# A change to a kernel

A Trainium2 kernel in Tile. Each change is traced through the code before it is run; then its result is given, and at the end why.

## The inputs

From the reference program:

~~~python
D_MODEL = 1024
BATCH = 1
SEQ = 512
DEPTH = 1
CHUNK = 64
D_MIX = D_MODEL
D_RNN = D_MIX // 2
RNN_BLOCKS = 8
RNN_BLOCK = D_RNN // RNN_BLOCKS
CONV_WIDTH = 4
RG_C = 8.0
N_HEADS = 8
HEAD_DIM = 64
D_ATTN = N_HEADS * HEAD_DIM
IDX_HEADS = 8
IDX_DIM = 64
TOPK_KEYS_MAX = 256
Q_BLOCK = 128
N_EXPERTS = 32
TOPK_EXPERTS = 4
D_FF = D_MODEL
SWIGLU_ALPHA = 1.702
SWIGLU_LIMIT = 7.0
MOE_BLOCK = 256
EPS = 1e-6
IN_SPLITS = [D_RNN, D_RNN, D_ATTN, D_ATTN, D_ATTN, IDX_HEADS * IDX_DIM, IDX_DIM, IDX_HEADS]
D_IN = sum(IN_SPLITS)
kernel_name = "hybrid_rglru_dsa_moe_adaln"
_drawn_inputs = setup_inputs
def setup_inputs(seed: int = 0) -> dict:
    key = jax.random.key(seed)
    ks = jax.random.split(key, 26)
    f32 = jnp.float32
    L = DEPTH
    def nrm(k, shape, scale):
        return jax.random.normal(k, shape, f32) * scale
    a_c = jax.random.uniform(ks[12], (L, D_RNN), f32, 0.81, 0.998)
    sig = a_c ** (1.0 / RG_C)
    return {
        "x": nrm(ks[0], (BATCH, SEQ, D_MODEL), 1.0),
        "c": nrm(ks[1], (BATCH, D_MODEL), 1.0),
        "w_ada": nrm(ks[2], (L, D_MODEL, 6 * D_MODEL), 0.5 * D_MODEL ** -0.5),
        "b_ada": nrm(ks[3], (L, 6 * D_MODEL), 0.02),
        "norm1_g": 1.0 + nrm(ks[4], (L, D_MODEL), 0.02),
        "w_in": nrm(ks[5], (L, D_MODEL, D_IN), D_MODEL ** -0.5),
        "conv_w": nrm(ks[6], (L, CONV_WIDTH, D_RNN), CONV_WIDTH ** -0.5),
        "conv_b": nrm(ks[7], (L, D_RNN), 0.02),
        "w_rg_a": nrm(ks[8], (L, RNN_BLOCKS, RNN_BLOCK, RNN_BLOCK), RNN_BLOCK ** -0.5),
        "b_rg_a": nrm(ks[9], (L, D_RNN), 0.02),
        "w_rg_x": nrm(ks[10], (L, RNN_BLOCKS, RNN_BLOCK, RNN_BLOCK), RNN_BLOCK ** -0.5),
        "b_rg_x": nrm(ks[11], (L, D_RNN), 0.02),
        "lru_lambda": jnp.log(sig) - jnp.log1p(-sig),
        "q_norm_g": 1.0 + nrm(ks[13], (L, HEAD_DIM), 0.02),
        "k_norm_g": 1.0 + nrm(ks[14], (L, HEAD_DIM), 0.02),
        "kidx_norm_g": 1.0 + nrm(ks[15], (L, IDX_DIM), 0.02),
        "rg_out_g": 1.0 + nrm(ks[16], (L, D_RNN), 0.02),
        "attn_out_g": 1.0 + nrm(ks[17], (L, D_ATTN), 0.02),
        "w_out": nrm(ks[18], (L, D_MIX, D_MODEL), D_MIX ** -0.5),
        "norm2_g": 1.0 + nrm(ks[19], (L, D_MODEL), 0.02),
        "w_router": nrm(ks[20], (L, D_MODEL, N_EXPERTS), D_MODEL ** -0.5),
        "b_router": nrm(ks[21], (L, N_EXPERTS), 0.01),
        "w1": nrm(ks[22], (L, N_EXPERTS, D_MODEL, 2 * D_FF), D_MODEL ** -0.5),
        "b1": nrm(ks[23], (L, N_EXPERTS, 2 * D_FF), 0.02),
        "w2": nrm(ks[24], (L, N_EXPERTS, D_FF, D_MODEL), D_FF ** -0.5),
        "b2": nrm(ks[25], (L, N_EXPERTS, D_MODEL), 0.02),
    }
def setup_inputs(seed=0):
    import zlib
    import numpy as np
    out = dict(_drawn_inputs(seed))
    spreads = {}
    factors = {'norm1_g': 3.487,
     'conv_b': 3.69,
     'b_rg_a': 8.0,
     'b_rg_x': 8.0,
     'q_norm_g': 8.0,
     'k_norm_g': 8.0,
     'kidx_norm_g': 4.812,
     'rg_out_g': 8.0,
     'attn_out_g': 8.0,
     'norm2_g': 3.954,
     'b_router': 7.618,
     'b1': 8.0,
     'b2': 43.744}
    for name, (base, spread) in spreads.items():
        noise = np.random.default_rng([zlib.crc32(name.encode()), seed]).standard_normal(out[name].shape)
        drawn = base * np.exp(spread * noise) if base else spread * noise
        out[name] = __import__('jax').numpy.asarray(drawn.astype(out[name].dtype))
    for name, factor in factors.items():
        out[name] = (out[name] * factor).astype(out[name].dtype)
    return out
~~~

## The kernel

This version passes the check below. Parts that the changes do not touch are left out, as marked.

~~~python
from contextlib import ExitStack
from functools import partial
import concourse.bass as bass
import concourse.tile as tile
from concourse import mybir
from concourse._compat import with_exitstack
F32 = mybir.dt.float32
F32R = mybir.dt.float32r
BF = mybir.dt.bfloat16
I32 = mybir.dt.int32
AF = mybir.ActivationFunctionType
OP = mybir.AluOpType
AX = mybir.AxisListType
PSUM = bass.MemoryType.PSUM
DRAM = bass.MemoryType.DRAM
S, D, H, HD, E, FF = 512, 1024, 8, 64, 32, 1024
NT = S // 128
KD = D // 128
EPS = 1e-6
NEG = -1.0e30
GONE = -3.0e38
LIMIT = 7.0
GLU_MAX = 6.9999532
CAP = 128
ARENA = 191
SLOT = 16
MAGIC = float(0x5F1FFFF9)
def at(ap, off, dims):
    return bass.AP(tensor=ap.tensor, offset=ap.offset + off, ap=dims)
@with_exitstack
def layer(ctx, tc, x, c, w_ada, b_ada, norm1_g, w_in, conv_w, conv_b, w_rg_a, b_rg_a, w_rg_x, b_rg_x,
# ... lines 32 to 34 left out
    V, A, T, G = nc.vector, nc.scalar, nc.tensor, nc.gpsimd
    dbg = dbg or {}
    def dump(name, t):
        if name in dbg:
            nc.gpsimd.dma_start(dbg[name], t)
    const = ctx.enter_context(tc.tile_pool(name="const", bufs=1))
    dram = ctx.enter_context(tc.tile_pool(name="dram", bufs=1, space=DRAM))
    psp = ctx.enter_context(tc.tile_pool(name="psp", bufs=1, space=PSUM))
    base = (nc.sbuf_usable_end - ARENA * 1024) // 1024 * 1024
    views = {}
    h2_d = dram.tile([S, D], F32, name="h2_d")
    mod_d = dram.tile([4, D], F32, name="mod_d")
    out_rows = out[0]
    bk = [psp.tile([128, 512], F32, name=f"bank{i}") for i in range(8)]
    turn = {}
    def bank(*which):
        n = turn[which] = turn.get(which, -1) + 1
        return bk[which[n % len(which)]]
    def mem(kb, *shape, dt=F32):
        n = 1
        for d in shape:
            n *= d
        key = (kb, n, dt)
        if key not in views:
            assert kb * 1024 % 32 == 0 and kb * 1024 + n * (2 if dt == BF else 4) <= nc.sbuf_usable_end - base
            views[key] = nc.alloc_sbuf_tensor_at(f"mem{len(views)}", [128, n], dt, offset=base + int(kb * 1024)).ap()
        v = views[key]
        if len(shape) > 1:
            names = "abcd"[:len(shape)]
            v = v.rearrange(f"p ({' '.join(names)}) -> p {' '.join(names)}", **dict(zip(names, shape)))
        return v
    def pair(kb, blocks, n, per, src):
        step = per * n / 256
        raw = [mem(kb + step * j, per, n) for j in range(blocks // per)]
        for j, t in enumerate(raw):
            src(t, slice(j * per, j * per + per))
        return raw, [mem(kb + step * j, per, n, dt=F32R) for j in range(blocks // per)]
    R = [SLOT * i for i in range(7)]
    hh, hl = mem(R[5], KD, S, dt=F32R), mem(R[6], KD, S, dt=F32R)
    qiT = mem(R[3], H, S, dt=F32R)
    zq, zk = mem(R[3], NT, 512), mem(R[3] + 8, NT, 512)
    yR, yB = mem(R[4], 4, S), mem(R[4] + 8, NT, 512)
    zv = mem(112, NT, 512)
    kiwi = mem(120, NT, HD + H)
    whi_at = (121.125, 131.375)
    wrt, cs32 = mem(139.375, KD, E), mem(140.375, KD, 32)
    xn = mem(141.625, NT, D)
    xr_gx = mem(141.625, 8, S + 3)
    xrp, gx = xr_gx[:, 0:4, :], xr_gx[:, 4:8, 0:S]
    kih, kil = mem(157.75, S, dt=F32R), mem(159.75, S, dt=F32R)
    kds = mem(161.75, S)
    rls = [mem(165.75 + 2 * j, S) for j in range(2)]
    masks = mem(169.75, 1280)
    mask = [masks[:, 64 * i * (i + 1):64 * (i + 1) * (i + 2)] for i in range(NT)]
    kh = mem(141.625, H, S, dt=F32R)
    kl = mem(161.75, 4, S, dt=F32R)
    qT = mem(174.75, H, S, dt=F32R)
    Ps = [mem(121.125 + 2 * j, S) for j in range(4)]
    PTs = [mem(129.125 + 2 * j, 4, 128) for j in range(4)]
    part = mem(R[6], NT, D)
    g1r = mem(157.75, D)
    A2r, sh2r = [mem(140.5 + 4 * j, D) for j in range(2)]
    sqB = mem(137.125, 512)
    jp = mem(187, 128, dt=I32)
    G.iota(jp, pattern=[[1, 128]], base=0, channel_multiplier=-1)
    ident = const.tile([128, 128], F32)
    V.tensor_scalar(ident, jp, 0.0, None, op0=OP.is_equal)
    later = const.tile([128, 128], BF)
    V.tensor_scalar(later, jp, 0.0, None, op0=OP.is_gt)
    onesb = const.tile([128, 128], BF)
    V.memset(onesb, 1.0)
    ones = const.tile([128, 32], F32)
    V.memset(ones, 1.0)
    slots = const.tile([128, 128], BF)
    G.iota(slots, pattern=[[1, 128]], base=0, channel_multiplier=0, allow_small_or_imprecise_dtypes=True)
    tok = const.tile([128, NT], F32)
    G.iota(tok, pattern=[[128, NT]], base=0, channel_multiplier=1, allow_small_or_imprecise_dtypes=True)
    fold = const.tile([128, E], F32)
    V.tensor_add(fold, ident[:, 0:32], ident[:, 32:64])
    V.tensor_add(fold, fold, ident[:, 64:96])
    V.tensor_add(fold, fold, ident[:, 96:128])
    def rstd_of(ss, n, name, t=None):
        if t is None:
            t = const.tile([128, 3, ss.shape[-1]], F32, name=name, tag=name, bufs=2)
        v, y, q = t[:, 0], t[:, 1], t[:, 2]
        V.tensor_scalar(v, ss, 1.0 / n, EPS, op0=OP.mult, op1=OP.add)
        yi = y.bitcast(I32)
        V.tensor_scalar(yi, v.bitcast(I32), 1, None, op0=OP.logical_shift_right)
        V.tensor_scalar(yi, yi, -1.0, MAGIC, op0=OP.mult, op1=OP.add)
        for a, b in ((0.703952253, 0.703952253 * 2.38924456), (0.5, 1.5), (0.5, 1.5)):
            V.scalar_tensor_tensor(q, y, -a, v, op0=OP.mult, op1=OP.mult)
            V.tensor_mul(q, q, y)
            V.scalar_tensor_tensor(y, q, b, y, op0=OP.add, op1=OP.mult)
        return y
    def hilo(hi, lo, src, sub=None):
        A.copy(hi, src)
        (sub or V).tensor_sub(lo, src, hi)
    def mm3(p, ah, al, bh, bl, k, n):
        T.matmul(p, ah, bh, start=(k == 0), stop=False)
        T.matmul(p, al, bh, start=False, stop=False)
        T.matmul(p, ah, bl, start=False, stop=(k == n - 1))
    for i in range(NT):
        nc.sync.dma_start(xn[:, i], x[0, i * 128:(i + 1) * 128, :])
    cc = const.tile([128, KD], F32)
# ... lines 139 to 142 left out
    def load_ada(v, k, n):
        t = ada[2 * (1 - v) + k // 4]
        nc.sync.dma_start(t[:, k % 4:k % 4 + n], wa_v[:, k:k + n, v * D:(v + 1) * D])
# ... lines 146 to 159 left out
    def load_vki(t, ks):
        nc.sync.dma_start(t[:, :, 0:256], wi_v[:, ks, 2304:2560])
        nc.sync.dma_start(t[:, :, 256:328], wi_v[:, ks, 3072:3144])
    def load_in(kb, c0, n=512):
        return pair(kb, KD, n, 2, lambda t, ks: nc.sync.dma_start(t, wi_v[:, ks, c0:c0 + n]))
    def part_of(t, a, b):
        return [v[:, :, a:b] for v in t[0]], [v[:, :, a:b] for v in t[1]]
    ss = const.tile([128, NT], F32)
    for i in range(NT):
        A.activation(mem(R[0] + 4 * i, D), xn[:, i, :], AF.Square, accum_out=ss[:, i:i + 1])
    for k in range(4, 8):
        load_ada(0, k, 1)
    w_vki = pair(R[2], KD, 328, 2, load_vki)
    w_qi = load_in(R[0], 2560)
    w_xr = load_in(R[1], 0)
    rs1 = rstd_of(ss, D, "rs1")
    for i in range(NT):
        V.tensor_scalar(xn[:, i, :], xn[:, i, :], rs1[:, i:i + 1], None, op0=OP.mult)
    xT = [mem(112 + 2 * k, S) for k in range(4)] + [mem(131.375 + 2 * k, S) for k in range(4)]
    for k in range(KD):
        p = bank(2, 3)
        for i in range(NT):
            T.transpose(p[:, i * 128:(i + 1) * 128], xn[:, i, k * 128:(k + 1) * 128], ident)
        (A.copy if k % 2 else V.tensor_copy)(xT[k], p)
    svt = const.tile([128, 67], F32)
    p0 = bank(7)
    T.transpose(p0[:, :67], sv, ident[:67, :67])
    V.tensor_copy(svt, p0[:, :67])
    bcols = svt[:, 43:67].rearrange("p (v k) -> p v k", v=3)
    cs = const.tile([128, KD], F32)
    A.activation(cs, cc, AF.Tanh, scale=0.5)
    V.scalar_tensor_tensor(cs, cs, 1.0, cc, op0=OP.add, op1=OP.mult)
    V.tensor_scalar(cs32, cs[:, :, None].to_broadcast([128, KD, 32]), 0.5, None, op0=OP.mult)
    pa = bank(6)
    for v in range(2):
# ... lines 195 to 201 left out
    for j in range(4):
        T.transpose(pt[:, j, :], ada1[:, j * 128:(j + 1) * 128], ident)
    A1 = const.tile([128, KD], F32)
    B1 = const.tile([128, KD], F32)
    for o, b, m in ((A1, 0, 0), (B1, 1, 64)):
        V.tensor_add(o.rearrange("p (g j) -> p g j", g=2), pt[:, :, m:m + 64:32].rearrange("p j g -> p g j"),
                     bcols[:, b, :].rearrange("p (g j) -> p g j", g=2))
    V.scalar_tensor_tensor(A1, A1, 1.0, bcols[:, 2, :], op0=OP.add, op1=OP.mult)
    for k in range(KD):
        h = mem(176.75 + 2 * (k % 4), S)
        (G if k % 2 else V).tensor_scalar(h, xT[k], A1[:, k:k + 1], B1[:, k:k + 1], op0=OP.mult, op1=OP.add)
        A.activation(hh[:, k, :], xT[k], AF.Identity, scale=A1[:, k:k + 1], bias=B1[:, k:k + 1])
        V.tensor_sub(hl[:, k, :], h, hh[:, k, :])
    V.tensor_scalar(svt[:, 20:28], svt[:, 20:28], 0.5, None, op0=OP.mult)
# ... lines 216 to 219 left out
    grg = lambda b: svt[:, 32 + b:33 + b]
    gat = lambda b: svt[:, 36 + b:37 + b]
    gq, gk, gki = svt[:, 40:41], svt[:, 41:42], svt[:, 42:43]
    coef = const.tile([128, 4], F32)
    A.activation(coef, svt[:, 28:32], AF.Exp, scale=-1.0)
    A.activation(coef, coef, AF.Ln, bias=1.0)
    V.tensor_scalar(coef, coef, -4.0, None, op0=OP.mult)
    npiece = [0]
    def split_in(raw, low, sub=None):
        npiece[0] += 1
        hi = mem(whi_at[(npiece[0] + 1) % 2], KD, raw[0].shape[2], dt=F32R)
        for q in range(4):
            hilo(hi[:, 2 * q:2 * q + 2], low[q], raw[q], sub)
        return hi, lambda k: low[k // 2][:, k % 2]
    def tok_piece(t, evac, sub=None):
        n = t[0][0].shape[2]
        hi, lo = split_in(*t, sub)
        for i in range(NT):
            p = bank(0, 1)
            sl = slice(i * 128, (i + 1) * 128)
            for k in range(KD):
                mm3(p[:, :n], hh[:, k, sl], hl[:, k, sl], hi[:, k, :], lo(k), k, KD)
            evac(i, p)
    def ch_piece(t, evac, b0, sub=None):
        hi, lo = split_in(*t, sub)
        for b in range(2):
            p = bank(0, 1)
            sl = slice(b * 128, (b + 1) * 128)
            for k in range(KD):
                mm3(p, hi[:, k, sl], lo(k)[:, sl], hh[:, k, :], hl[:, k, :], k, KD)
            evac(b0 + b, p)
    def halves(piece, t, evac, sub=None):
        for a in range(2):
            piece(part_of(t, 256 * a, 256 * a + 256), *evac(a), sub)
    def ev_vki(i, p):
        A.copy(zv[:, i, 256:512], p[:, 0:256])
        A.copy(kiwi[:, i, :], p[:, 256:328])
    def ev_tok(z, c0):
        return lambda i, p: A.copy(z[:, i, c0:c0 + 256], p[:, :256])
    def ev_qi(b, p):
        a, o = 2 * b, 2 * b + 1
        A.copy(qiT[0:64, a, :], p[0:64])
        V.tensor_sub(qiT[64:128, a, :], p[0:64], qiT[0:64, a, :])
        A.copy(qiT[64:128, o, :], p[64:128])
        V.tensor_sub(qiT[0:64, o, :], p[64:128], qiT[64:128, o, :])
    def ev_xr(b, p):
        A.copy(xrp[:, b, 3:], p)
    def ev_xg(b, p):
        A.copy(gx[:, b, :], p)
    hi, lo = split_in(*w_vki)
    ps = [bk[j] for j in (0, 1, 4, 5)]
# ... lines 271 to 282 left out
    ssk = const.tile([128, NT], F32)
# ... lines 284 to 291 left out
    A.activation(kih, p, AF.Copy, scale=gki)
    V.scalar_tensor_tensor(kil, p, gki, kih, op0=OP.mult, op1=OP.subtract)
    wis = const.tile([128, NT, H], F32)
    V.tensor_scalar(wis, kiwi[:, :, HD:], float(8 ** -0.5), None, op0=OP.mult)
    rl_n = [0]
    def scores(i):
        n = 128 * (i + 1)
        sc = mask[i]
        for h in range(H):
            p = bank(2, 3)
            q = qiT[:, h, i * 128:(i + 1) * 128]
            T.matmul(p[:, :n], q, kih[:, :n], start=True, stop=False)
            T.matmul(p[:, :n], q, kil[:, :n], start=False, stop=True)
            rl_n[0] += 1
            rl = rls[rl_n[0] % 2]
            A.activation(rl[:, :n], p[:, :n], AF.Relu, scale=float(HD ** -0.5))
            if h == 0:
                V.tensor_scalar(sc[:, :n], rl[:, :n], wis[:, i, 0:1], None, op0=OP.mult)
            else:
                V.scalar_tensor_tensor(sc[:, :n], rl[:, :n], wis[:, i, h:h + 1], sc[:, :n], op0=OP.mult, op1=OP.add)
        V.memset(sc[0:64, n - 64:n], NEG)
    m8s = [[const.tile([128, 8], F32, name=f"m8{i}{j}") for j in range(2)] for i in range(1, NT)]
    def select(i, r):
        sc, m8 = mask[i], m8s[i - 1][r % 2]
        V.max(m8, sc)
        V.match_replace(sc, m8, sc, GONE)
        if r == 15:
            V.tensor_scalar(sc, sc, 0.5 * GONE, NEG, op0=OP.is_gt, op1=OP.mult)
    V.memset(mask[0], 0.0)
    V.memset(mask[0][0:64, 64:128], NEG)
    bd = mem(R[4] + 8, 2, 4, 128)
    def load_bd():
        G.memset(bd, 0.0)
        for g, w in enumerate((w_rg_a, w_rg_x)):
            for s in range(2):
                nc.sync.dma_start(bd[s * 64:(s + 1) * 64, g, :, s * 64:(s + 1) * 64],
                                    w[0, s::2].rearrange("b i j -> i b j"))
    rg_u, rg_m = mem(174.75, 4, S), mem(182.75, 4, S)
    def rg_in(b):
        u, m, a = rg_u[:, b], rg_m[:, b], xrp[:, b, 3:]
        A.activation(u, xrp[:, b, 0:S], AF.Identity, scale=cw(0, b), bias=cb(b))
        for j in range(1, 4):
            V.scalar_tensor_tensor(u, xrp[:, b, j:j + S], cw(j, b), u, op0=OP.mult, op1=OP.add)
        pr, pi = bank(4, 5), bank(4, 5)
        T.matmul(pr, bd[:, 0, b, :], u, start=True, stop=True)
        T.matmul(pi, bd[:, 1, b, :], u, start=True, stop=True)
        A.activation(m, pr, AF.Tanh, scale=0.5, bias=bra(b))
        A.activation(pi, pi, AF.Tanh, scale=0.5, bias=brx(b))
        V.scalar_tensor_tensor(u, pi, 1.0, u, op0=OP.add, op1=OP.mult)
        A.activation(a, m, AF.Exp, scale=coef[:, b:b + 1], bias=coef[:, b:b + 1])
        A.activation(m, m, AF.Tanh, scale=coef[:, b:b + 1], bias=coef[:, b:b + 1])
        A.activation(pr, a, AF.Square)
        V.scalar_tensor_tensor(m, pr, 1.0, m, op0=OP.add, op1=OP.mult)
    def rg_out():
        A.activation(rg_m, rg_m, AF.Sqrt, scale=-0.25)
        A.activation(gx, gx, AF.Gelu_apprx_tanh)
        for b in range(4):
            G.tensor_mul(rg_u[:, b], rg_u[:, b], rg_m[:, b])
            V.tensor_tensor_scan(yR[:, b], xrp[:, b, 3:], rg_u[:, b], 0.0, OP.mult, OP.add)
            G.tensor_mul(yR[:, b], gx[:, b], yR[:, b])
    nld = [0]
    ats = (174.75, 182.75), (R[3], R[3] + 8, 157.75)
    def modulate(st):
# ... lines 355 to 369 left out
        if st == 0:
            V.scalar_tensor_tensor(rowf[64:128, :], rowf[64:128, :], 1.0, n2row[64:128, :], op0=OP.add, op1=OP.mult)
        nc.sync.dma_start(mod_d[2 * st:2 * st + 2, :].rearrange("v (h n) -> (v h) n", h=2), rowf[0:128:32, :])
    for i in range(1, NT):
# ... lines 374 to 387 left out
    brt = const.tile([128, E], F32)
    nc.scalar.dma_start(brt, at(b_router, 0, [[0, 128], [1, E]]))
    nc.scalar.dma_start(wrt, w_router[0].rearrange("(p k) e -> p k e", k=KD))
    b1t = const.tile([96, 2 * FF], BF)
# ... lines 392 to 394 left out
    b1o = b1f[0:96].rearrange("p (f two) -> p f two", two=2)[:, :, 1]
    G.tensor_scalar(b1o, b1o, 1.0, None, op0=OP.add)
    G.tensor_copy(b1t, b1f[0:96])
    for j in range(1, 3):
        for q in range(j, 3):
            c = slice(32 * q, 32 * q + 32)
            G.tensor_sub(b1f[c], b1f[c], b1t[c])
            G.tensor_copy(b1t[c], b1f[c])
    w_v = load_in(R[1], 2048, 256)
    dump("gx", gx)
    dump("xr", xrp)
    dump("yR", yR)
    def norm_heads(z, name, kb, tmp):
        sa = const.tile([128, NT * H], F32, name="sa" + name)
        for i in range(NT):
            sq = tmp[i % 2].rearrange("p (h d) -> p h d", h=H)
            A.activation(sq, z[:, i].rearrange("p (h d) -> p h d", h=H), AF.Square)
            V.reduce_sum(sa[:, i * H:(i + 1) * H], sq, axis=AX.X)
        return rstd_of(sa, HD, name, mem(kb, 3, NT * H)).rearrange("p (i h) -> p i h", i=NT)
    def prep_k(pr, r):
        k2 = mem(R[4] + 8 + 4 * (pr % 2), NT, 2, 2, HD)
        for i in range(NT):
            z = zk[:, i, pr * 128:(pr + 1) * 128].rearrange("p (h d) -> p h d", h=2)
            V.tensor_mul(k2[:, i], z[:, :, None, :].to_broadcast([128, 2, 2, HD]),
                         r[:, i, 2 * pr:2 * pr + 2, None, None].to_broadcast([128, 2, 2, HD]))
        for s in range(2):
            a = slice(64 * s, 64 * s + 64)
            p = bank(4, 5)
            for i in range(NT):
                T.transpose(p[:, i * 128:(i + 1) * 128], k2[:, i, s].rearrange("p a d -> p (a d)"), ident)
            A.activation(kh[:, 2 * pr + s, :], p, AF.Copy, scale=gk)
            V.scalar_tensor_tensor(kl[a, pr, :], p[a], gk[a], kh[a, 2 * pr + s, :], op0=OP.mult, op1=OP.subtract)
    def prep_q(pr):
        p = bank(4, 5)
        for i in range(NT):
            T.transpose(p[:, i * 128:(i + 1) * 128], zq[:, i, pr * 128:(pr + 1) * 128], ident)
        for s in range(2):
            a, b = slice(64 * s, 64 * s + 64), slice(64 - 64 * s, 128 - 64 * s)
            h = 2 * pr + s
            A.activation(qT[a, h, :], p[a], AF.Copy, scale=gq[a])
            V.scalar_tensor_tensor(qT[b, h, :], p[a], gq[a], qT[a, h, :], op0=OP.mult, op1=OP.subtract)
    def rows_of(t, v):
        nc.sync.dma_start(t, at(mod_d, v * D, [[0, 128], [1, D]]))
    def split_out(a, kb, g):
        raw, low = wo[a]
        hi = mem(kb, 4, D, dt=F32R)
        for b in range(4):
            G.tensor_mul(raw[b][:, 0], raw[b][:, 0], g1r)
            A.activation(hi[:, b], raw[b][:, 0], AF.Copy, scale=g(b))
            V.scalar_tensor_tensor(low[b][:, 0], raw[b][:, 0], g(b), hi[:, b], op0=OP.mult, op1=OP.subtract)
        return hi, [v[:, 0] for v in low]
    ssA = const.tile([128, NT], F32)
    mh, ml = mem(R[3] + 8, 4, S, dt=F32R), mem(R[4], 4, S, dt=F32R)
    def rg_half():
        p = bank(7)
        sq = mem(R[4] + 8, 4, S)
        for b in range(4):
            A.activation(sq[:, b], yR[:, b], AF.Square)
            T.matmul(p[32 * b:32 * b + 32, :], ones, sq[:, b], start=True, stop=True)
        V.tensor_copy(sq[:, 0], p)
        p = bank(7)
        for i in range(NT):
            T.matmul(p[:, i:i + 1], sq[:, 0, i * 128:(i + 1) * 128], fold[:, 0:1], start=True, stop=True)
        V.tensor_copy(ssA, p[:, 0:NT])
        r = rstd_of(ssA, 512, "rs1")
        for b in range(4):
            hilo(mh[:, b], ml[:, b], yR[:, b])
        wh, wl = split_out(0, R[1], grg)
        return r, wh, wl
    def rg_out_tile(i, r, wh, wl):
        for n in range(2):
            p = bank(0, 1)
            ns = slice(n * 512, (n + 1) * 512)
            for b in range(4):
                sl = slice(i * 128, (i + 1) * 128)
                mm3(p, mh[:, b, sl], ml[:, b, sl], wh[:, b, ns], wl[b][:, ns], b, 4)
            V.scalar_tensor_tensor(part[:, i, ns], p, r[:, i:i + 1], part[:, i, ns], op0=OP.mult, op1=OP.add)
    halves(tok_piece, w_k, lambda a: (ev_tok(zk, 256 * a),), G)
    rk = norm_heads(zk, "k", 191, rls)
    tok_piece(w_v, ev_tok(zv, 0))
    for pr in range(4):
        prep_k(pr, rk)
    w_q = load_in(R[2], 1024)
    wo_v = w_out[0].rearrange("(b p) n -> p b n", p=128)
    wo = [None, None]
    def load_wo(a):
        wo[a] = pair(R[2 * a], 4, D, 1, lambda t, bs: nc.sync.dma_start(t, wo_v[:, 4 * a + bs.start:4 * a + bs.stop]))
    load_wo(0)
    rows_of(g1r, 0)
    half_a = rg_half()
    halves(tok_piece, w_q, lambda a: (ev_tok(zq, 256 * a),))
    for i in range(NT):
        nc.sync.dma_start(part[:, i], x[0, i * 128:(i + 1) * 128, :])
    load_wo(1)
    rq = norm_heads(zq, "q", 191.5, [mem(174.75 + 2 * j, S) for j in range(2)])
    for i in range(NT):
        z = zq[:, i].rearrange("p (h d) -> p h d", h=H)
        (G if i % 2 else V).tensor_mul(z, z, rq[:, i, :, None].to_broadcast([128, H, HD]))
    for pr in range(4):
        prep_q(pr)
    natt = [0]
    def attend(i):
        n = 128 * (i + 1)
        ts = slice(i * 128, (i + 1) * 128)
        po = bank(6)
        sums = const.tile([128, 2, H], F32, name="sums", tag="sums", bufs=2)
        for h in range(H):
            pr, s = h // 2, h % 2
            a = slice(64 * s, 64 * s + 64)
            p = bank(2, 3)
            T.matmul(p[:, :n], qT[:, h, ts], kh[:, h, :n], start=True, stop=False)
            T.matmul(p[:, :n], qT[a, h, ts], kl[a, pr, :n], start=False, stop=True)
            natt[0] += 1
            P, PT = Ps[natt[0] % 4], PTs[natt[0] % 4]
            low = const.tile([128, 1], F32, name="low", tag="low", bufs=4)
            V.tensor_tensor_reduce(P[:, :n], p[:, :n], mask[i], -float(HD ** -0.5), 3.0e38, OP.add, OP.min, low)
            A.activation(P[:, :n], P[:, :n], AF.Exp, scale=-1.0, bias=low, accum_out=sums[:, 0, h:h + 1])
            pp = bank(4, 5)
            for j in range(i + 1):
                T.transpose(pp[:, j * 128:(j + 1) * 128], P[:, j * 128:(j + 1) * 128], ident)
            (A.copy if h % 2 else V.tensor_copy)(PT[:, 0:i + 1, :], pp[:, :n].rearrange("p (j q) -> p j q", j=i + 1))
            for j in range(i + 1):
                T.matmul(po[:, h * HD:(h + 1) * HD], PT[:, j, :], zv[:, j, h * HD:(h + 1) * HD],
                         start=(j == 0), stop=(j == i))
        V.reciprocal(sums[:, 1], sums[:, 0])
        V.tensor_mul(yB[:, i].rearrange("p (h d) -> p h d", h=H), po.rearrange("p (h d) -> p h d", h=H),
                     sums[:, 1, :, None].to_broadcast([128, H, HD]))
    selb = const.tile([128, NT, E], BF)
    gts = const.tile([128, NT, E], F32)
    c0 = const.tile([128, E], F32)
    def router_weights():
        cols = const.tile([128, 2, KD], F32, name="cols2")
        for j in range(2):
            nc.sync.dma_start(cols[:, j, :], at(mod_d, (1 + j) * D, [[KD, 128], [1, KD]]))
        p = bank(7)
        for k in range(KD):
            T.matmul(p[:, :E], cols[:, 1, k:k + 1].to_broadcast([128, 128]), wrt[:, k, :], start=(k == 0), stop=(k == KD - 1))
        V.tensor_add(c0, p[:, :E], brt)
        V.tensor_mul(wrt, wrt, cols[:, 0, :, None].to_broadcast([128, KD, E]))
    def mix_tile(i, wh, wl):
        y = yB[:, i]
        ssB = const.tile([128, 1], F32, name="ssB", tag="ssB", bufs=2)
        A.activation(sqB, y, AF.Square, accum_out=ssB)
        r = rstd_of(ssB, 512, "rB")
        bh, bl = [mem(R[4] + 4 * (i % 2) + 2 * j, 4, 128, dt=F32R) for j in range(2)]
        p = bank(4, 5).rearrange("p (b t) -> p b t", b=4)
        for b in range(4):
            T.transpose(p[:, b], y[:, b * 128:(b + 1) * 128], ident)
        hilo(bh, bl, p)
        o = part[:, i]
        for n in range(2):
            p = bank(0, 1)
            ns = slice(n * 512, (n + 1) * 512)
            for b in range(4):
                mm3(p, bh[:, b], bl[:, b], wh[:, b, ns], wl[b][:, ns], b, 4)
            V.scalar_tensor_tensor(o[:, ns], p, r, o[:, ns], op0=OP.mult, op1=OP.add)
    def router_tile(i):
        o = part[:, i]
        x2T = mem(112 + 4 * (i % 2), KD, 128)
        h2 = mem(172 + 4 * (i % 2), D)
        for q in range(2):
            p = bank(4, 5)
            for k in range(4):
                T.transpose(p[:, k * 128:(k + 1) * 128], o[:, 4 * q + k::KD], ident)
            A.copy(x2T[:, 4 * q:4 * q + 4, :], p.rearrange("p (k t) -> p k t", k=4))
        ss2 = const.tile([128, 1], F32, name="ss2", tag="ss2", bufs=2)
        A.activation(h2, o, AF.Square, accum_out=ss2)
        p = bank(7)
        for k in range(KD):
            T.matmul(p[:, :E], x2T[:, k, :], wrt[:, k, :], start=(k == 0), stop=(k == KD - 1))
        r = rstd_of(ss2, D, "r2")
        lg = const.tile([128, E], F32, name="lgr", tag="lgr", bufs=2)
        V.scalar_tensor_tensor(lg, p[:, :E], r, c0, op0=OP.mult, op1=OP.add)
        if "logits" in dbg:
            nc.gpsimd.dma_start(dbg["logits"][i * 128:(i + 1) * 128, :], lg)
        m8 = const.tile([128, 12], F32, name="m8r", tag="m8r", bufs=2)
        V.max(m8[:, 0:8], lg)
        V.tensor_scalar(m8[:, 8:12], m8[:, 0:4], -1.0, None, op0=OP.mult)
        V.memset(m8[:, 4:8], 3.0e38)
        mr = const.tile([128, E], F32, name="mr", tag="mr", bufs=2)
        V.match_replace(mr, m8[:, 0:8], lg, GONE)
        V.tensor_scalar(selb[:, i, :], mr, 0.5 * GONE, None, op0=OP.is_lt)
        st = const.tile([128, 6], F32, name="str", tag="str", bufs=2)
        A.activation(st[:, 2:6], m8[:, 0:4], AF.Exp, bias=m8[:, 8:9], accum_out=st[:, 0:1])
        A.activation(lg, lg, AF.Exp, bias=m8[:, 8:9])
        for q in range(2):
            ns = slice(q * 512, (q + 1) * 512)
            V.scalar_tensor_tensor(h2[:, ns], o[:, ns], r, A2r[:, ns], op0=OP.mult, op1=OP.mult)
            (V if q else G).tensor_add(h2[:, ns], h2[:, ns], sh2r[:, ns])
        nc.sync.dma_start(h2_d[i * 128:(i + 1) * 128, :], h2)
        V.reciprocal(st[:, 1:2], st[:, 0:1])
        V.scalar_tensor_tensor(gts[:, i, :], lg, st[:, 1:2], selb[:, i, :], op0=OP.mult, op1=OP.mult)
    for r in range(16):
        for i in (2, 3):
            select(i, r)
    upto_me = mem(191.5, 128, dt=BF)
    V.tensor_sub(upto_me, onesb, later)
    for i in (3, 2, 1, 0):
        attend(i)
    router_weights()
    for i in range(NT):
        rg_out_tile(i, *half_a)
    for t, v in ((A2r, 1), (sh2r, 2)):
        rows_of(t, v)
    half_b = split_out(1, R[5], gat)
    for i in (3, 2, 1):
        mix_tile(i, *half_b)
    router_tile(3)
    mix_tile(0, *half_b)
    for i in (2, 1, 0):
        router_tile(i)
    BT = 32
    BLOCKS = [3, 3] + [4] * 6 + [3] * 10 + [2] * 12 + [1] * 2
    ranks = {n: [r for r in range(2, E) if BLOCKS[r] == n] for n in (1, 2, 3, 4)}
    ORDER = [0, 1] + [ranks[n].pop(0) for n in [4, 2, 3, 2, 3] * 5 + [4, 2, 1, 2, 1]]
    NBS = [BLOCKS[r] for r in ORDER]
    xgs = [mem(144, D), mem(112, D), mem(116, D)]
    xTs = [mem(124 + 4 * j, KD, CAP) for j in range(2)]
    aT = mem(132, 4, 2, 128)
    biasb = [mem(136 + 2 * j, 512) for j in range(2)]
    act = mem(140, 4, 256)
    ys = [mem(120 + 2 * j, 512) for j in range(2)]
    g2h = mem(187, 512)
    b2f = mem(183, D)
    ysum = mem(189, 512)[0:64]
    gT = mem(189, S)
    nslot = [0]
    slots_at = (R[0], R[1], R[3], R[2], R[5], R[4], R[6], 148, 164)
    out_half = out_rows.rearrange("s (m n) -> (s m) n", m=2)
    idx_all = const.tile([128, E], I32)
    idx_h = const.tile([128, 2, E], I32)
    gate_h = const.tile([128, 2, E], F32)
    spread = mem(180, 256).rearrange("p (r b m t) -> p r b m t", r=2, b=2, m=2)
    mvec = const.tile([128, 1], F32)
    foldb = const.tile([128, 2], BF)
    rpos = const.tile([128, E], F32)
    tgs = [const.tile([128, 2, 8], F32, name=f"rtg{j}") for j in range(2)]
    sels = const.tile([128, NT, E], BF)
    gtss = const.tile([128, NT, E], F32)
    perm = const.tile([128, E], F32)
    permb = const.tile([128, E], BF)
    ids = const.tile([128, E], I32)
    cnt = const.tile([128, E], F32)
    pos = const.tile([128, NT, E], F32)
    pay = const.tile([128, NT, E, 5], BF)
    gone = const.tile([128, E], F32)
    for m in range(2):
        G.tensor_copy(spread[:, :, :, m, :], ident.rearrange("p (r b t) -> p r b t", r=2, b=2))
    for j in range(4):
        G.memset(mvec[32 * j:32 * j + 32], float(j % 2))
    G.tensor_copy(foldb, fold[:, 0:2])
    for t in tgs:
        G.memset(t, 0.0)
    for i in range(NT):
        G.memset(pay[:, i, :, 0], float(i))
        G.tensor_copy(pay[:, i, :, 1], tok[:, 0:1].to_broadcast([128, E]))
    for j in range(E):
        G.memset(rpos[:, j:j + 1], float(ORDER[j]))
        G.memset(gone[:, j:j + 1], float(BT * NBS[j]))
    for j in range(2):
        nc.scalar.dma_start(g2h[64 * j:64 * j + 64, :], at(mod_d, 3 * D, [[512, 2], [0, 32], [1, 512]]))
    def places(sel, gate, c0, c1):
        n = c1 - c0
        pp, pn = bank(2, 3), bank(2, 3)
        for i in range(NT):
            c = slice(i * E, i * E + n)
            for j in range(i):
                T.matmul(pp[:, c], onesb, sel[:, j, c0:c1], start=(j == 0), stop=False)
            T.matmul(pp[:, c], later, sel[:, i, c0:c1], start=(i == 0), stop=True)
            T.matmul(pn[:, c], upto_me, sel[:, i, c0:c1], start=True, stop=(i == NT - 1))
            for j in range(i + 1, NT):
                T.matmul(pn[:, c], onesb, sel[:, j, c0:c1], start=False, stop=(j == NT - 1))
        un, df, rem = [mem(150 + 0.5 * j, NT, E)[:, :, 0:n] for j in range(3)]
        V.tensor_add(un, pn[:, :NT * E].rearrange("p (i e) -> p i e", i=NT)[:, :, 0:n], tok[:, :, None].to_broadcast([128, NT, n]))
        V.tensor_sub(df, pp[:, :NT * E].rearrange("p (i e) -> p i e", i=NT)[:, :, 0:n], un)
        V.tensor_mul(df, df, sel[:, :, c0:c1])
        V.tensor_add(pos[:, :, c0:c1], df, un)
# ... lines 672 to 677 left out
    def rank_experts():
        p = bank(2, 3)
        for i in range(NT):
            T.transpose(p[0:E, i * 128:(i + 1) * 128], gts[:, i, :], ident)
        A.copy(gT[0:E], p[0:E])
        pc = bank(2, 3)
        for j in range(NT):
            T.matmul(pc[:, 0:E], onesb, selb[:, j, :], start=(j == 0), stop=(j == NT - 1))
        key = mem(151.5, 3, E)
        mine = mem(152, 8)
        V.tensor_scalar(key[:, 1], slots[:, 0:E], -1.0, float(E - 1), op0=OP.mult, op1=OP.add)
        V.tensor_scalar(key[:, 2, 0:2], key[:, 1, 0:2], float(E * 1024), None, op0=OP.mult)
        V.tensor_add(key[:, 1, 0:2], key[:, 1, 0:2], key[:, 2, 0:2])
        V.scalar_tensor_tensor(key[:, 0], pc[:, 0:E], float(E), key[:, 1], op0=OP.mult, op1=OP.add)
        V.tensor_mul(key[:, 2], key[:, 0], fold)
        V.reduce_sum(mine[:, 1:2], key[:, 2], axis=AX.X)
# ... lines 694 to 698 left out
        for i in range(NT):
            T.matmul(p[:, i * E:(i + 1) * E], gT[0:E, i * 128:(i + 1) * 128], perm[0:E], start=True, stop=True)
        T.matmul(p[:, NT * E:NT * E + E], tok[0:E, 0:1].to_broadcast([E, 128]), perm[0:E], start=True, stop=True)
        V.tensor_copy(gtss, p[:, :NT * E].rearrange("p (i e) -> p i e", i=NT))
        V.tensor_copy(ids, p[:, NT * E:NT * E + E])
        V.tensor_scalar(sels, gtss, 0.0, None, op0=OP.is_gt)
# ... lines 705 to 708 left out
    def wslot(blocks, n, src):
        nslot[0] += 1
        kb = slots_at[(nslot[0] - 1) % len(slots_at)]
        t = [mem(kb + 8 * j, blocks, n) for j in range(2)]
        for j in range(2):
            nc.sync.dma_start(t[j], src(j))
        return t
    nroute = [0]
    def route(e0, n, place=None, load=None):
# ... lines 718 to 720 left out
        for e in range(e0, e0 + n):
            oh = mem(181 + e % 2, NT, CAP, dt=BF)
            for i in range(NT):
                V.tensor_scalar(oh[:, i, :], slots, place(i, e), None, op0=OP.is_equal)
# ... lines 725 to 727 left out
        v = const.tile([128, 8, 5], F32, name="rtv", tag="rtv", bufs=2)
        nroute[0] += 1
        tg = tgs[nroute[0] % 2]
        V.tensor_copy(v[:, :n], p[:, :8 * n].rearrange("p (n c) -> p n c", c=8)[:, :, 0:5])
        V.scalar_tensor_tensor(tg[:, 0, :n], v[:, :n, 0], 128.0, v[:, :n, 1], op0=OP.mult, op1=OP.add)
        V.tensor_copy(idx_all[:, e0:e0 + n], tg[:, 0, :n])
        V.tensor_add(v[:, :n, 2], v[:, :n, 2], v[:, :n, 3])
        V.tensor_add(tg[:, 1, :n], v[:, :n, 2], v[:, :n, 4])
        p = bank(4, 5)
        for r in range(2):
            T.matmul(p[:, 16 * r:16 * r + 16], spread[:, r].rearrange("p b m t -> p (b m t)"),
                     tg.rearrange("p c e -> p (c e)"), start=True, stop=True)
        u = p[:, 0:32].rearrange("p (r c e) -> p r c e", r=2, c=2)
        V.tensor_scalar(idx_h[:, :, e0:e0 + n], u[:, :, 0, :n], 2.0, mvec, op0=OP.mult, op1=OP.add)
        V.tensor_copy(gate_h[:, :, e0:e0 + n], u[:, :, 1, :n])
    def gather(r, to, nb):
        a = slice(0, BT * nb)
        G.indirect_dma_start(out=xgs[to][a], out_offset=None, in_=h2_d,
                             in_offset=bass.IndirectOffsetOnAxis(ap=idx_all[a, r:r + 1], axis=0))
    def turn_x(j, frm, nb):
        n = BT * (4 if nb == 3 else nb)
        for q in range(2):
            p = bank(4, 5).rearrange("p (k t) -> p k t", k=4)
            for k in range(4):
                T.transpose(p[:, k, 0:n], xgs[frm][0:n, 4 * q + k::KD], ident[0:n, 0:n])
            (V.tensor_copy if q else A.copy)(xTs[j % 2][:, 4 * q:4 * q + 4, 0:n], p[:, :, 0:n])
    def bias(j, col):
        p = bank(4, 5)
        for n in range(4):
            T.matmul(p[32 * n:32 * n + 32, :], col[0:96].to_broadcast([96, 32]), b1t[:, n * 512:(n + 1) * 512], start=True, stop=True)
        A.copy(biasb[j % 2], p)
    def load_up(src):
        return [t for q in range(4) for t in wslot(1, 2 * FF, lambda j: src[:, 2 * q + j:2 * q + j + 1, :])]
    def load_down(src):
        return [t for q in range(2) for t in wslot(2, D, lambda j: src[:, 2 * q + j])]
    def up(j, w, nb):
        xT = xTs[j % 2]
        for k in range(KD):
            for b in range(nb):
                for n in range(4):
                    T.matmul(bk[b][32 * n:32 * n + 32, :], xT[:, k, BT * b:BT * b + BT], w[k][:, 0, n * 512:(n + 1) * 512],
                             start=(k == 0), stop=(k == KD - 1))
    def glu(j, nb):
        for b in range(nb):
            V.tensor_add(bk[b], bk[b], biasb[j % 2])
            u = bk[b].rearrange("p (f two) -> p f two", two=2)
            A.activation(act[:, b], u[:, :, 0], AF.Gelu_apprx_sigmoid)
            V.tensor_scalar(u[:, :, 1], u[:, :, 1], LIMIT + 1.0, 1.0 - LIMIT, op0=OP.min, op1=OP.max)
            V.scalar_tensor_tensor(act[:, b], act[:, b], GLU_MAX, u[:, :, 1], op0=OP.min, op1=OP.mult)
    def turn_act(nb):
        for r in range((nb + 1) // 2):
            p = bank(4, 5).rearrange("p (b c t) -> p b c t", b=2, c=2)
            m = min(2, nb - 2 * r)
            for b in range(m):
                for c in range(2):
                    T.transpose(p[:, b, c], act[:, 2 * r + b, c::2], ident)
            (V.tensor_copy if r else A.copy)(aT[:, 2 * r:2 * r + m], p[:, 0:m])
# ... lines 785 to 798 left out
    def add_out(j, nb):
        for h in range((nb + 1) // 2):
            a = slice(0, 64 * min(2, nb - 2 * h))
            if nb - 2 * h == 1:
                A.copy(ysum, bk[6 + h][64:128])
                V.tensor_add(ysum, bk[6 + h][a], ysum)
            V.scalar_tensor_tensor(ys[h][a], ysum if nb - 2 * h == 1 else bk[6 + h][a], gate_h[a, h, j:j + 1], g2h[a],
                                   op0=OP.mult, op1=OP.mult)
            G.indirect_dma_start(out=out_half, out_offset=bass.IndirectOffsetOnAxis(ap=idx_h[a, h, j:j + 1], axis=0),
                                 in_=ys[h][a], in_offset=None, compute_op=OP.add)
    def gated_bias():
        nc.scalar.dma_start(b2f[0:E], b2[0])
        g2r = mem(140, D)[0:E]
        nc.scalar.dma_start(g2r, at(mod_d, 3 * D, [[0, E], [1, D]]))
        V.tensor_mul(b2f[0:E], b2f[0:E], g2r)
        for i in range(NT):
            for n in range(2):
                p = bank(2, 3)
                ns = slice(n * 512, (n + 1) * 512)
                T.matmul(p, gT[0:E, i * 128:(i + 1) * 128], b2f[0:E, ns], start=True, stop=True)
                V.tensor_add(part[:, i, ns], part[:, i, ns], p)
            nc.scalar.dma_start(out_rows[i * 128:(i + 1) * 128, :], part[:, i])
# ... lines 821 to 823 left out
    def expert(j):
        if j < 2:
            return slice(j, j + 1)
        if j not in whose:
            whose[j] = nc.values_load(ids[0:1, j:j + 1], engines=[mybir.EngineType.SP], min_val=0, max_val=E - 1)
        return bass.ds(whose[j], 1)
# ... lines 830 to 859 left out
    nb = const.tile([128, E], F32)
    upto = const.tile([128, E], F32)
# ... lines 862 to 866 left out
    V.tensor_scalar(nb, over, 0.0, None, op0=OP.is_gt)
# ... lines 868 to 871 left out
    more = const.tile([128, 1], I32)
    V.tensor_copy(more, upto[:, E - 1:E])
    now = const.tile([128, 1], F32)
    V.memset(now, 0.0)
    selb1 = const.tile([128, 1], BF)
    blocks = nc.values_load(more[0:1, 0:1], min_val=0, max_val=E * S // CAP)
    with tc.For_i(0, blocks, 1):
        col = const.tile([128, 6], F32)
        ei = const.tile([128, 1], I32)
        hot = mem(112.5, E)
        V.tensor_scalar(wk, upto, now, None, op0=OP.is_le)
# ... lines 883 to 891 left out
        V.tensor_scalar(now, now, 1.0, None, op0=OP.add)
# ... lines 893 to 923 left out
_INS = ['x', 'c', 'w_ada', 'b_ada', 'norm1_g', 'w_in', 'conv_w', 'conv_b', 'w_rg_a', 'b_rg_a', 'w_rg_x', 'b_rg_x',
        'lru_lambda', 'q_norm_g', 'k_norm_g', 'kidx_norm_g', 'rg_out_g', 'attn_out_g', 'w_out', 'norm2_g',
        'w_router', 'b_router', 'w1', 'b1', 'w2', 'b2']
def kernel(**inputs):
# ... lines 928 to 932 left out
    for name in _INS:
        a = np.ascontiguousarray(inputs[name])
        arrays[f"in_{name}_dram"] = a
        args.append(nc.dram_tensor(f"in_{name}_dram", a.shape, mybir.dt.from_np(a.dtype), kind="ExternalInput").ap())
    args.append(nc.dram_tensor("out_0_dram", (1, S, D), F32, kind="ExternalOutput").ap())
# ... lines 938 to 942 left out
~~~

## The check

Each version is built for the chip and then run in the instruction-level simulator with its race detector on. The run must end, and the outputs must be finite and agree with the reference within bounds. A version can fail by a data race, a semaphore race, a deadlock, NaN or inf, wrong values, a read of memory that it has not written, or a refusal by the build. The simulator fills memory that was never written with NaN and refuses most reads of bytes that still belong to an earlier tile. Tile gives a tile its slot at its first write; tiles of one tag take their slots in the order in which the code first writes them, while other ready work may be reordered; a deadlock over slots is found when the kernel is built. The race detector takes semaphore waits and drains, with what follows from them, as order. Queue order serves between TensorE's matmuls and transposes, except in the row-tile case below; on another engine it does not order a compute instruction's write after an earlier compute instruction's read, whatever the distance. It also counts as data races, when nothing orders them, two engines on one PSUM bank and 32-partition quadrant, reads included; two matmuls from different row tiles of one tiling mode into one bank and quadrant; and two Pool instructions in which different Q7 cores both read or both write the same 16 partitions, the cores being counted from each operand's start partition. A wait on an engine's compute instruction covers its earlier compute instructions. Most reads of SBUF or PSUM bytes last written under another tensor's name are refused, padding included.

## Change 1, to the kernel above

~~~diff
--- before.py
+++ after.py
@@ -73,7 +73,7 @@
     hh, hl = mem(R[5], KD, S, dt=F32R), mem(R[6], KD, S, dt=F32R)
     qiT = mem(R[3], H, S, dt=F32R)
     zq, zk = mem(R[3], NT, 512), mem(R[3] + 8, NT, 512)
-    yR, yB = mem(R[4], 4, S), mem(R[4] + 8, NT, 512)
+    yR = mem(R[4], 4, S)
     zv = mem(112, NT, 512)
     kiwi = mem(120, NT, HD + H)
     whi_at = (121.125, 131.375)
@@ -461,14 +461,13 @@
             hilo(mh[:, b], ml[:, b], yR[:, b])
         wh, wl = split_out(0, R[1], grg)
         return r, wh, wl
-    def rg_out_tile(i, r, wh, wl):
-        for n in range(2):
-            p = bank(0, 1)
-            ns = slice(n * 512, (n + 1) * 512)
-            for b in range(4):
-                sl = slice(i * 128, (i + 1) * 128)
-                mm3(p, mh[:, b, sl], ml[:, b, sl], wh[:, b, ns], wl[b][:, ns], b, 4)
-            V.scalar_tensor_tensor(part[:, i, ns], p, r[:, i:i + 1], part[:, i, ns], op0=OP.mult, op1=OP.add)
+    def rg_out_half(i, n, r, wh, wl):
+        p = bk[0]
+        ns = slice(n * 512, (n + 1) * 512)
+        for b in range(4):
+            sl = slice(i * 128, (i + 1) * 128)
+            mm3(p, mh[:, b, sl], ml[:, b, sl], wh[:, b, ns], wl[b][:, ns], b, 4)
+        V.scalar_tensor_tensor(part[:, i, ns], p, r[:, i:i + 1], part[:, i, ns], op0=OP.mult, op1=OP.add)
     halves(tok_piece, w_k, lambda a: (ev_tok(zk, 256 * a),), G)
     rk = norm_heads(zk, "k", 191, rls)
     tok_piece(w_v, ev_tok(zv, 0))
@@ -493,32 +492,47 @@
     for pr in range(4):
         prep_q(pr)
     natt = [0]
-    def attend(i):
+    bhl = [[mem(kb + 2 * j, 4, 128, dt=F32R) for j in range(2)] for kb in (R[4] + 8, R[4] + 12, R[3], R[3] + 4)]
+    rBs = {}
+    def attend(i, filler):
         n = 128 * (i + 1)
         ts = slice(i * 128, (i + 1) * 128)
-        po = bank(6)
+        po = bank(6).rearrange("p (b t) -> p b t", b=4)
         sums = const.tile([128, 2, H], F32, name="sums", tag="sums", bufs=2)
-        for h in range(H):
-            pr, s = h // 2, h % 2
-            a = slice(64 * s, 64 * s + 64)
-            p = bank(2, 3)
-            T.matmul(p[:, :n], qT[:, h, ts], kh[:, h, :n], start=True, stop=False)
-            T.matmul(p[:, :n], qT[a, h, ts], kl[a, pr, :n], start=False, stop=True)
-            natt[0] += 1
-            P, PT = Ps[natt[0] % 4], PTs[natt[0] % 4]
-            low = const.tile([128, 1], F32, name="low", tag="low", bufs=4)
-            V.tensor_tensor_reduce(P[:, :n], p[:, :n], mask[i], -float(HD ** -0.5), 3.0e38, OP.add, OP.min, low)
-            A.activation(P[:, :n], P[:, :n], AF.Exp, scale=-1.0, bias=low, accum_out=sums[:, 0, h:h + 1])
-            pp = bank(4, 5)
+        for pr in range(4):
+            PTp = []
+            for s in range(2):
+                h = 2 * pr + s
+                a = slice(64 * s, 64 * s + 64)
+                p = bank(2, 3, 7, 1)
+                T.matmul(p[:, :n], qT[:, h, ts], kh[:, h, :n], start=True, stop=False)
+                T.matmul(p[:, :n], qT[a, h, ts], kl[a, pr, :n], start=False, stop=True)
+                natt[0] += 1
+                P, PT = Ps[natt[0] % 4], PTs[natt[0] % 4]
+                low = const.tile([128, 1], F32, name="low", tag="low", bufs=4)
+                V.tensor_tensor_reduce(P[:, :n], p[:, :n], mask[i], -float(HD ** -0.5), 3.0e38, OP.add, OP.min, low)
+                A.activation(P[:, :n], P[:, :n], AF.Exp, scale=-1.0, bias=low, accum_out=sums[:, 0, h:h + 1])
+                V.reciprocal(sums[:, 1, h:h + 1], sums[:, 0, h:h + 1])
+                V.tensor_scalar(P[:, :n], P[:, :n], sums[:, 1, h:h + 1], None, op0=OP.mult)
+                pp = bank(4, 5)
+                for j in range(i + 1):
+                    T.transpose(pp[:, j * 128:(j + 1) * 128], P[:, j * 128:(j + 1) * 128], ident)
+                A.copy(PT[:, 0:i + 1, :], pp[:, :n].rearrange("p (j q) -> p j q", j=i + 1))
+                PTp.append(PT)
             for j in range(i + 1):
-                T.transpose(pp[:, j * 128:(j + 1) * 128], P[:, j * 128:(j + 1) * 128], ident)
-            (A.copy if h % 2 else V.tensor_copy)(PT[:, 0:i + 1, :], pp[:, :n].rearrange("p (j q) -> p j q", j=i + 1))
-            for j in range(i + 1):
-                T.matmul(po[:, h * HD:(h + 1) * HD], PT[:, j, :], zv[:, j, h * HD:(h + 1) * HD],
-                         start=(j == 0), stop=(j == i))
-        V.reciprocal(sums[:, 1], sums[:, 0])
-        V.tensor_mul(yB[:, i].rearrange("p (h d) -> p h d", h=H), po.rearrange("p (h d) -> p h d", h=H),
-                     sums[:, 1, :, None].to_broadcast([128, H, HD]))
+                for s in range(2):
+                    h = 2 * pr + s
+                    T.matmul(po[64 * s:64 * s + 64, pr], zv[:, j, h * HD:(h + 1) * HD], PTp[s][:, j, :],
+                             start=(j == 0), stop=(j == i))
+            if filler:
+                filler.pop(0)()
+        bh, bl = bhl[i]
+        hilo(bh, bl, po)
+        A.activation(sqB, po.rearrange("p b t -> p (b t)"), AF.Square)
+        ps = bank(4, 5)
+        for b in range(4):
+            T.matmul(ps[:, 0:1], sqB[:, b * 128:(b + 1) * 128], ones[:, 0:1], start=(b == 0), stop=(b == 3))
+        rBs[i] = rstd_of(ps[:, 0:1], 512, "rB", const.tile([128, 3, 1], F32, name=f"rB{i}"))
     selb = const.tile([128, NT, E], BF)
     gts = const.tile([128, NT, E], F32)
     c0 = const.tile([128, E], F32)
@@ -531,23 +545,14 @@
             T.matmul(p[:, :E], cols[:, 1, k:k + 1].to_broadcast([128, 128]), wrt[:, k, :], start=(k == 0), stop=(k == KD - 1))
         V.tensor_add(c0, p[:, :E], brt)
         V.tensor_mul(wrt, wrt, cols[:, 0, :, None].to_broadcast([128, KD, E]))
-    def mix_tile(i, wh, wl):
-        y = yB[:, i]
-        ssB = const.tile([128, 1], F32, name="ssB", tag="ssB", bufs=2)
-        A.activation(sqB, y, AF.Square, accum_out=ssB)
-        r = rstd_of(ssB, 512, "rB")
-        bh, bl = [mem(R[4] + 4 * (i % 2) + 2 * j, 4, 128, dt=F32R) for j in range(2)]
-        p = bank(4, 5).rearrange("p (b t) -> p b t", b=4)
+    def mix_half(i, n, wh, wl):
+        bh, bl = bhl[i]
+        o = part[:, i]
+        p = bk[n]
+        ns = slice(n * 512, (n + 1) * 512)
         for b in range(4):
-            T.transpose(p[:, b], y[:, b * 128:(b + 1) * 128], ident)
-        hilo(bh, bl, p)
-        o = part[:, i]
-        for n in range(2):
-            p = bank(0, 1)
-            ns = slice(n * 512, (n + 1) * 512)
-            for b in range(4):
-                mm3(p, bh[:, b], bl[:, b], wh[:, b, ns], wl[b][:, ns], b, 4)
-            V.scalar_tensor_tensor(o[:, ns], p, r, o[:, ns], op0=OP.mult, op1=OP.add)
+            mm3(p, bh[:, b], bl[:, b], wh[:, b, ns], wl[b][:, ns], b, 4)
+        V.scalar_tensor_tensor(o[:, ns], p, rBs[i], o[:, ns], op0=OP.mult, op1=OP.add)
     def router_tile(i):
         o = part[:, i]
         x2T = mem(112 + 4 * (i % 2), KD, 128)
@@ -589,18 +594,20 @@
             select(i, r)
     upto_me = mem(191.5, 128, dt=BF)
     V.tensor_sub(upto_me, onesb, later)
-    for i in (3, 2, 1, 0):
-        attend(i)
+    fill = [partial(rg_out_half, i, n, *half_a) for i in range(NT) for n in range(2)]
+    attend(3, fill)
+    half_b = split_out(1, R[5], gat)
+    attend(2, fill)
     router_weights()
-    for i in range(NT):
-        rg_out_tile(i, *half_a)
+    fill = [partial(mix_half, i, n, *half_b) for i in (3, 2) for n in range(2)]
+    attend(1, fill)
+    attend(0, [])
     for t, v in ((A2r, 1), (sh2r, 2)):
         rows_of(t, v)
-    half_b = split_out(1, R[5], gat)
-    for i in (3, 2, 1):
-        mix_tile(i, *half_b)
     router_tile(3)
-    mix_tile(0, *half_b)
+    for i in (1, 0):
+        for n in range(2):
+            mix_half(i, n, *half_b)
     for i in (2, 1, 0):
         router_tile(i)
     BT = 32
~~~

### Trace

1. The diff, hunk by hunk.
 - `yB` is no longer created; `yR` stays at R[4].
 - `rg_out_tile` becomes `rg_out_half(i, n, ...)`, always on `bk[0]`.
 - New `bhl`: eight F32R views of 2 KiB. New dict `rBs`.
 - `attend(i, filler)`: scores rotate over banks 2, 3, 7, 1; P is normalised before its transpose; the PV product lands transposed in bank 6 as two 64-partition halves; one filler runs per head pair; the end writes bh/bl, `sqB`, a sum in bank 4 or 5, and a const tile `rB{i}`.
 - `mix_tile` becomes `mix_half(i, n, ...)` on `bk[n]`, without `ssB`, the transpose or its own rstd.
 - The main order changes: `split_out(1, ...)` now follows `attend(3)`, `router_weights` follows `attend(2)`, and the mixes are spread out.

2. Names. Does anything still need `yB`, `rg_out_tile` or `mix_tile`? In the printed lines, `yB` was used only in `attend` and `mix_tile`, and every printed call of the other two is replaced. Lines 355 to 369 and 374 to 387 are left out and not guessed at. `partial` is imported at the top. All names resolve in what is printed.

3. Fillers. The first list has 8 entries: (0,0), (0,1), (1,0), and so on to (3,1). `attend(3, fill)` pops one per `pr`, four in all, covering tiles 0 and 1. `attend(2, fill)` pops tiles 2 and 3. The second list has 4 entries, (3,0), (3,1), (2,0), (2,1), all popped by `attend(1, fill)`. `attend(0, [])` pops none. The loop `for i in (1, 0)` does the remaining four halves. Each half of each tile is added exactly once by each of the two functions.

4. Is a mix run before its inputs? Tiles 3 and 2 are mixed in `attend(1)`, after `attend(3)` and `attend(2)` set `bhl` and `rBs`. `half_b` is bound before the partials are built. `router_tile(3)` follows both mixes of tile 3 and `rows_of`. `router_weights` precedes every `router_tile`. Order holds.

5. Addresses of `bhl` with R = 0, 16, ..., 96: i=0 at 72 and 74, i=1 at 76 and 78, i=2 at 48 and 50, i=3 at 52 and 54 KiB.
 - 48 to 56 is `zq`, whose last readers are the transposes of `prep_q`, earlier in program order.
 - 56 to 64 is `mh` and 64 to 72 is `ml`, both untouched; that matters because `rg_out_half` still reads them after `attend(3)` begins.
 - 72 to 80 held `k2` and `sq` of `rg_half`; both were read before `attend`.
 Each view is written in full (512 elements) by `hilo(bh, bl, po)` before `mix_half` reads it under the same name. Nothing stale is read.

6. Can the early `split_out(1, R[5], gat)` land on live bytes? It writes 80 to 96, formerly `hh`, last read by the `w_q` pieces. Its raw weights are at 32 to 48, and `g1r` at 157.75 to 161.75 lies between `kh` (ending at 157.625) and `kl` (starting at 161.75). It touches no attention operand.

7. `sqB` at 137.125 to 139.125 is now written during attention. PTs end at 129.125 + 8 = 137.125 and `wrt` starts at 139.375. A2r and sh2r overlay `kh` from 141.625, but `rows_of` comes after `attend(0)`, so the write follows the last read of `kh`. Closed.

8. Bank 6 geometry. `po[64 * s:64 * s + 64, pr]` takes zv [128, 64] as stationary and PT [128, 128] as moving operand, giving [64, 128]. Output starts at partition 0 or 64, a legal column tile; both operands are F32. Row tile is the full 128 in both cases, so no two row tiles meet.

9. Do the interleaved groups destroy each other's accumulation? For i=3, j=0 has start on s=0, then on s=1; j=1 to 3 add. The Trainium skill's PSUM page gives the cleared zero region on trn2 as one bank times the quadrants written: s=0 writes quadrants 0 and 1, s=1 quadrants 2 and 3. They are independent. The next `pr` clears bits for columns whose groups are already complete; data stay. For i=0, start and stop fall on one matmul. Sound.

10. Row tiles in score banks. The second score matmul uses K=64 at rows 0 or 64 by s. The rotation index runs 2, 3, 7, 1, and eight heads per call keep it aligned: s=0 always takes 2 or 7, s=1 always 3 or 1. Hence the two 64-row tiles never share a bank. Banks 1 and 7 are otherwise used by matmuls spanning all rows (`mix_half` n=1, `router_weights`), with their readers tracked on the same `bk` tiles.

11. PSUM readers at the end of `attend`: ACT copies `po`, DVE subtracts, then ACT squares `po`. The square does not depend by data on the subtraction, so could two engines read bank 6 together? Tile orders any same-bank pair of two engines within a tensor, and `po` is a view of the one tile `bank6`; the pair is serialised. The next call's matmuls into bank 6 wait for these reads by the same tracking.

12. Values. Partition of `po` is 64·s + d and block is pr, so channel 128·b + p equals 64·h + d with h = 2b + s, the layout the old transpose of `yB` gave. P has queries on partitions, so `sums[:, 1, h:h + 1]` scales each row rightly before the transpose. Squares sum over partitions through `ones[:, 0:1]` and over four blocks by start at b=0 and stop at b=3, giving the sum over 512 channels per query on partitions; `rstd_of(..., 512, ...)` matches. The numbers agree up to rounding.

13. Operands. `rstd_of` reads one PSUM input in a DVE `tensor_scalar`. `tensor_sub(bl, po, bh)` has one PSUM and one SBUF input. PSUM is touched by no Pool instruction. `rB{i}` has four names in `const`, each [128, 3, 1], 12 bytes padded to 32: 128 bytes; removed are `rB` (2 × 32) and `ssB` (2 × 32), also 128. Space is unchanged.

14. Pairs of P/PT. PTs cycle through four, so `PTp` holds two distinct buffers, and a third head writes another. `low` (4 slots) and `sums` (2 slots) are first written in code order, and their last readers do not depend on a later allocation. No slot cycle is visible.

15. Weighing: no fault was found on any printed line. The riskiest new access is the ACT square of `po` beside the DVE subtraction on bank 6, closed by Tile's ordering of same-bank pairs; the next is the pair of open groups in bank 6, closed by their disjoint quadrants. The forecast is that the version passes, with some doubt left for the hidden lines.

Verdict before the run: it passes the check (chance of passing: 86 in 100).

### Result

The version passed the check.

## Why change 1 passed

A near version read memory that it had not written, or went out of bounds:

~~~text
RuntimeError: Attempt to read data for sbuf tensor mem18_91 (id: 24) accessed memory that's potentially conflicting with
  - mem31_104 (line 60, id: 37)
~~~

From that version to this one:

~~~diff
--- before.py
+++ after.py
@@ -600,9 +600,9 @@
     attend(2, fill)
     router_weights()
-    for t, v in ((A2r, 1), (sh2r, 2)):
-        rows_of(t, v)
     fill = [partial(mix_half, i, n, *half_b) for i in (3, 2) for n in range(2)]
     attend(1, fill)
     attend(0, [])
+    for t, v in ((A2r, 1), (sh2r, 2)):
+        rows_of(t, v)
     router_tile(3)
     for i in (1, 0):
~~~

The easiest place to break is where `rows_of` stands. By the order of the `mem` calls, counted from zero, `mem18` is `kh` and `mem31` is `A2r`. `kh` takes 141.625 to 157.625 KiB. `A2r` takes 140.5 to 144.5 and `sh2r` 144.5 to 148.5, so `A2r` covers all of head 0 and part of head 1, and `sh2r` the rest of head 1, head 2 and part of head 3.

In the near version `rows_of(t, v)` came before `attend(1, fill)` and `attend(0, [])`, whose `T.matmul(p[:, :n], qT[:, h, ts], kh[:, h, :n], ...)` still needed `kh`. The run refused a read of `mem18_91` as conflicting with `mem31_104`. The rule is the check's: most reads of bytes last written under another tensor's name are refused, and this matmul's read of `kh` is one of them. The message gives the pair.

In this version `attend(0, [])` stands above the `for t, v in ((A2r, 1), (sh2r, 2))` loop, so every read of `kh` precedes the overwrite, and `router_tile(3)`, the first reader of both rows, follows it. The old kernel also called `rows_of` after all four `attend` calls.

The other moved work has homes clear of live data: the `bhl` views lie on the finished `zq` and on 72 to 80 KiB, away from `mh` and `ml`.

The trace in hindsight. Step 7 decided it: "`rows_of` comes after `attend(0)`, so the write follows the last read of `kh`". The near run shows what happens without that order. Step 15 ranked the square of `po` in bank 6 as riskier; the near run's message says nothing of bank 6.

One step is false. Step 10: "Banks 1 and 7 are otherwise used by matmuls spanning all rows"; the early transpose into `bank(7)` with `ident[:67, :67]` spans 67 rows. It precedes attention, and `V.tensor_copy(svt, p0[:, :67])` reads it before TensorE's next write to bank 7, which Tile makes wait for that read; the finding stands.

The pass settles, in the simulator, the doubts over bank 6 and the hidden lines; the chip was not run. Step 2 set the hidden lines aside openly.

To carry over. When a change moves attention calls past loads into hand-placed buffers, compare each load's address range with every operand the later calls still read, here `A2r` and `sh2r` against `kh`, and check that the load stands after the last of those calls.
